# A change to a kernel

A Trainium2 kernel in raw Bass. Each change is traced through the code before it is run; then its result is given, and at the end why.

## The inputs

From the reference program:

~~~python
D_MODEL = 1024
BATCH = 1
SEQ = 256
DEPTH = 2
GRID_W = 64
ROPE_THETA = 10000.0
NORM_EPS = 1e-6
Q_BLOCK = 128
GDN_HEADS = 4
GDN_DK = 128
GDN_DV = 128
GDN_CONV = 5
GDN_CHUNK = 64
DIFF_HEADS = 4
DIFF_DQK = 64
DIFF_DV = 2 * DIFF_DQK
GQA_HEADS = 8
GQA_KV = 2
GQA_DH = 64
N_BRANCH = 3
GDN_W = GDN_HEADS * GDN_DV
DIFF_W = DIFF_HEADS * DIFF_DV
GQA_W = GQA_HEADS * GQA_DH
GDN_QKV = GDN_HEADS * (2 * GDN_DK + GDN_DV)
IN_SIZES = (
    GDN_QKV,
    GDN_W,
    2 * GDN_HEADS,
    2 * GDN_HEADS,
    DIFF_HEADS * 2 * DIFF_DQK,
    DIFF_HEADS * 2 * DIFF_DQK,
    DIFF_W,
    GQA_HEADS * GQA_DH,
    GQA_KV * GQA_DH,
    GQA_KV * GQA_DH,
    N_BRANCH * D_MODEL,
)
IN_COLS = sum(IN_SIZES)
N_GROUPS = 4
EXPERTS_PER_GROUP = 8
N_EXPERTS = N_GROUPS * EXPERTS_PER_GROUP
TOPK = 2
EXPERT_FF = 512
MOE_BLOCK = 256
kernel_name = 'hybrid_gdn_diff_axialgqa_hiermoe_encoder'
~~~

The reference program's inputs, by name, type and shape:

~~~text
x: float32 [1, 256, 1024]
attn_norm_w: float32 [2, 1024]
w_in: float32 [2, 1024, 7440]
gdn_conv_w: float32 [2, 5, 1536]
gdn_a_log: float32 [2, 2, 4]
gdn_dt_bias: float32 [2, 2, 4]
gdn_norm_w: float32 [2, 128]
diff_lambda: float32 [2, 4, 64]
diff_norm_w: float32 [2, 128]
gqa_q_norm_w: float32 [2, 64]
gqa_k_norm_w: float32 [2, 64]
w_branch_a: float32 [2, 512, 1024]
w_branch_b: float32 [2, 512, 1024]
w_branch_c: float32 [2, 512, 1024]
w_out: float32 [2, 1024, 1024]
ffn_norm_w: float32 [2, 1024]
router_group_w: float32 [2, 1024, 4]
router_group_b: float32 [2, 4]
router_expert_w: float32 [2, 1024, 32]
router_expert_b: float32 [2, 32]
expert_w_gate: float32 [2, 32, 1024, 512]
expert_w_up: float32 [2, 32, 1024, 512]
expert_w_down: float32 [2, 32, 512, 1024]
final_norm_w: float32 [1024]
~~~

## The kernel

This version passes the check below. Parts that the changes do not touch are left out, as marked.

~~~python
import concourse.bass as bass
from concourse import mybir
from contextlib import ExitStack
import math
F32 = mybir.dt.float32
F32R = mybir.dt.float32r
I32 = mybir.dt.int32
ALU = mybir.AluOpType
ACT = mybir.ActivationFunctionType
AX = mybir.AxisListType
P = 128
D_MODEL = 1024
SEQ = 256
NT = SEQ // P
KC = D_MODEL // P
EPS = 1e-6
HEADS = 4
# ... lines 18 to 22 left out
FF = 512
CAP = 32
ROUNDS = SEQ // CAP
SETS = 3
# ... lines 27 to 29 left out
C_Q, C_Z, C_BA, C_DQ, C_DK, C_DV, C_CQ, C_CKV, C_GATE = 0, 1536, 2048, 2064, 2576, 3088, 3600, 4112, 4368
RING = 6
# ... lines 32 to 34 left out
U_OUT = 18
N_FIXED = 20
K_IDENT, K_ONES, K_UF, K_UB, K_SF, K_SB = (128 * n for n in range(6))
K_LEVEL0 = 768
K_LEVEL = K_LEVEL0 + 2 * 128
K_COSD = K_LEVEL + 2 * LEVELS * 64
K_SIND, K_COSG, K_SING = K_COSD + 128, K_COSD + 256, K_COSD + 384
# ... lines 42 to 49 stand in the diff
    import numpy as np
    c = np.zeros((P, K_ALL), np.float32)
    r, j = np.arange(P)[:, None], np.arange(P)[None, :]
    c[:, K_IDENT:K_IDENT + P] = r == j
    c[:, K_ONES:K_ONES + P] = 1
# ... lines 55 to 58 left out
    for n in range(LEVELS):
        s = 1 << n
        m = (r // (2 * s) == j // (2 * s)) & (r % (2 * s) >= s) & (j % (2 * s) < s)
        for d, mask in enumerate((m, m.T)):
            cols = (np.arange(P) >> n & 1) == d
# ... lines 64 to 66 left out
    def rope(pos, dim):
        inv = np.float32(1.0) / np.power(np.float32(10000.0), np.arange(0, dim, 2, dtype=np.float32) / np.float32(dim))
        ang = pos.astype(np.float32)[:, None] * inv[None, :].astype(np.float32)
        cos, sin = np.cos(ang), np.sin(ang)
        return np.concatenate([cos, cos], 1), np.concatenate([-sin, sin], 1)
    pos = np.arange(SEQ)
# ... lines 73 to 75 left out
    for at, t in ((K_COSD, cd), (K_SIND, sd), (K_COSG, np.concatenate([cr, cc], 1)), (K_SING, np.concatenate([sr, sc], 1))):
        c[:, at:at + 128] = t.reshape(NT, P, 64).transpose(1, 0, 2).reshape(P, 128)
    c[:, K_IOTA:K_IOTA + SEQ] = np.arange(SEQ)
    for l in range(2):
        init = 0.8 - 0.6 * math.exp(-0.3 * l)
        c[:, K_LAM + 2 * l] = init
# ... lines 82 to 89 stand in the diff
def encoder_trunk(nc, x, attn_norm_w, w_in, gdn_conv_w, gdn_a_log, gdn_dt_bias, gdn_norm_w, diff_lambda, diff_norm_w,
                  gqa_q_norm_w, gqa_k_norm_w, w_branch_a, w_branch_b, w_branch_c, w_out, ffn_norm_w, router_group_w,
                  router_group_b, router_expert_w, router_expert_b, expert_w_gate, expert_w_up, expert_w_down,
                  final_norm_w, consts, out):
    depth = w_in.shape[0]
# ... lines 95 to 102 left out
    ring = sb("ring", RING * 4096)
    x_sb = sb("x_sb", NT * D_MODEL)
    hT = sb("hT", KC * SEQ)
    xn = sb("xn", NT * D_MODEL)
    cst = sb("cst", K_ALL)
    arena = sb("arena", 16160)
# ... lines 109 to 111 left out
    ps = [top.enter_context(nc.psum_tensor(f"ps{i}", [P, 512], F32)) for i in range(8)]
    def view(t, at, *dims):
        n = math.prod(dims)
        v = t[:, at:at + n]
        if len(dims) == 1:
            return v
        names = "abcd"[:len(dims)]
        return v.rearrange(f"p ({' '.join(names)}) -> p {' '.join(names)}", **dict(zip(names, dims)))
    ident = cst[:, K_IDENT:K_IDENT + P]
    ones = cst[:, K_ONES:K_ONES + P]
    cum = [cst[:, K_UF:K_UF + P], cst[:, K_UB:K_UB + P]]
    strict = [cst[:, K_SF:K_SF + P], cst[:, K_SB:K_SB + P]]
    def level0(direction):
        return cst[:, K_LEVEL0 + direction * P:K_LEVEL0 + (direction + 1) * P]
    def level(direction, n):
        return cst[:, K_LEVEL + (direction * LEVELS + n) * 64:K_LEVEL + (direction * LEVELS + n + 1) * 64]
    X = view(x_sb, 0, NT, D_MODEL)
    HT = view(hT, 0, KC, SEQ)
    XN = view(xn, 0, NT, D_MODEL)
# ... lines 131 to 152 left out
    ss, rstd = tiny(NT), tiny(NT)
# ... lines 154 to 199 left out
    QT, KT = view(arena, 8960, HEADS, SEQ), view(arena, 9984, HEADS, SEQ)
# ... lines 201 to 220 left out
    w_lo = [rounded(f"w_low{n}", "ring", n * 4096, 4096) for n in range(RING)]
    yT_hi = [rounded(f"yT_high{n}", "arena", 1024 * n, HEADS, SEQ) for n in range(3)]
    yT_lo = [rounded(f"yT_low{n}", "arena", at, HEADS, SEQ) for n, at in enumerate((3072, 11040, 15136))]
    merged = view(arena, 13088, NT, D_MODEL)
    ysq, ysq_a = view(arena, 11040, 1024), view(arena, 15136, 1024)
    sel = view(arena, 0, NT, CAP)
# ... lines 227 to 237 stand in the diff
    def slot(u):
        return ring[:, (u % RING) * 4096:(u % RING + 1) * 4096]
    def expert_slot(n):
        return slot(n) if n < RING else view(arena, 3872 + (n - RING) * 4096, 4096)
    def unit8(u):
        return slot(u).rearrange("p (c n) -> p c n", c=8)
    def bcast(ap, shape):
        return ap.broadcast_to(shape)
    names = {}
    def sem(name):
        names[name] = top.enter_context(nc.semaphore(name))
# ... lines 249 to 258 stand in the diff
        eng.wait_ge(landed[u % RING], 16 * (u // RING + 1))
    def load_unit(sp, l, u):
        if u >= RING:
            sp.wait_ge(*used_at[u - RING])
        cols = {U_DQ: C_DQ, U_DK: C_DK, U_DV: C_DV, U_CQ: C_CQ, U_GQ: C_Q, U_GK: C_Q + 512, U_GV: C_Q + 1024, U_Z: C_Z}
        for k, b in enumerate(ORDER):
            cols[U_GATE0[k]] = C_GATE + b * D_MODEL
            cols[U_GATE1[k]] = C_GATE + b * D_MODEL + 512
        if u in U_BRANCH:
            w = (w_branch_a, w_branch_b, w_branch_c)[ORDER[U_BRANCH.index(u)]]
            src = w[bass.ds(l, 1)].rearrange("o (c p) n -> p (o c) n", p=P)
            dst = slot(u).rearrange("p (c n) -> p c n", c=4)
        elif u == U_CKV:
            src = w_in[bass.ds(l, 1), :, C_CKV:C_CKV + 256].rearrange("o (p c) n -> p (o c) n", c=KC)
            dst = unit8(u)[:, :, 0:256]
        elif u >= U_OUT:
            n = u - U_OUT
            src = w_out[bass.ds(l, 1), :, n * 512:(n + 1) * 512].rearrange("o (p c) n -> p (o c) n", c=KC)
            dst = unit8(u)
        else:
            src = w_in[bass.ds(l, 1), :, cols[u]:cols[u] + 512].rearrange("o (p c) n -> p (o c) n", c=KC)
            dst = unit8(u)
        sp.dma_start(dst, src).then_inc(landed[u % RING], 16)
    def last_unit(n):
        return max(u for u in range(N_FIXED) if u % RING == n)
    def load_expert(sp, l, e, n):
        if n % 3 < 2:
# ... lines 286 to 292 stand in the diff
    def chain(eng, s):
        count = [0]
        def link(ins):
            count[0] += 1
            ins.then_inc(s, 1)
# ... lines 298 to 307 left out
    def roots(pool, asked, given, args):
        for n, a in enumerate(args):
            pool.wait_ge(asked, n + 1)
            half = cst[:, K_HALF:K_HALF + math.prod(a.shape[1:])]
# ... lines 312 to 314 left out
    def norm_act(act, done):
        for t in range(NT):
            act.activation(junk[:, t], X[:, t], ACT.Square, accum_out=ss[:, t:t + 1]).then_inc(done, 1)
    def norm_dve(v, squares, root, xn_ready):
        ask, got = root
        v.wait_ge(squares, NT)
# ... lines 321 to 333 stand in the diff
        for j in (0, 2):
            act.wait_ge(turned, j + 1)
            for c in (2 * j, 2 * j + 1):
                ins = act.activation(HT[:, c], banks[j][:, (c % 2) * SEQ:(c % 2 + 1) * SEQ], ACT.Copy,
                                     scale=1.0 if gain is None else gain[:, c:c + 1])
            ins.then_inc(done, 1)
    def scaled_dve(v, turned, gain, done, banks):
        for j in (1, 3):
            v.wait_ge(turned, j + 1)
            for c in (2 * j, 2 * j + 1):
                src = banks[j][:, (c % 2) * SEQ:(c % 2 + 1) * SEQ]
                if gain is None:
                    ins = v.tensor_copy(HT[:, c], src)
                else:
                    ins = v.tensor_scalar(HT[:, c], src, gain[:, c:c + 1], None, ALU.mult)
            ins.then_inc(done, 1)
    s_x, s_cst = (top.enter_context(nc.semaphore(n)) for n in ("x_landed", "constants_landed"))
    with nc.Block() as block:
        @block.sync
        def _(sp):
            sp.dma_start(X, x.rearrange("b (t p) d -> p (b t) d", p=P)).then_inc(s_x, 16)
            sp.dma_start(cst[:, :], consts).then_inc(s_cst, 16)
    with nc.Fori(0, depth) as l:
        a_squares, a_asked, a_root, a_xn, a_turned, a_done = sem("a_squares"), sem("a_root_asked"), sem("a_root"), sem("a_xn"), sem("a_turned"), sem("a_done")
        a_par, a_late, a_convt = sem("a_params"), sem("a_late_params"), sem("a_convT")
        with nc.Block() as block:
            @block.sync
            def _(sp):
# ... lines 362 to 381 left out
                for dst, src in early:
                    sp.dma_start(dst, src).then_inc(a_par, 16)
                for u in range(2):
                    load_unit(sp, l, u)
                for dst, src in late:
                    sp.dma_start(dst, src).then_inc(a_late, 16)
# ... lines 388 to 405 left out
            def _(pool):
                pool.wait_ge(s_cst, 16)
                roots(pool, a_asked, a_root, [rstd])
# ... lines 409 to 411 left out
            def _(pe):
                pe.wait_ge(s_cst, 16)
                transpose_pe(pe, XN, a_xn, a_turned, ps[0:4])
                pe.wait_ge(a_par, 16 * 5)
                pe.transpose(ps[4][:, 0:60], convrows[0:60], ident[0:60, 0:60]).then_inc(a_convt, 1)
        b_hh, b_hl, b_hi, b_lo, b_used = (sem("b_" + n) for n in ("hT_high", "hT_low", "w_high", "w_low", "w_used"))
        b_free, b_rope, b_turned, b_out = sem("b_free"), sem("b_rope"), sem("b_turned"), sem("b_out")
        b_chain, b_sq, b_ba, b_asked, b_root = sem("b_chain"), sem("b_squares"), sem("b_ba"), sem("b_root_asked"), sem("b_root")
# ... lines 420 to 426 left out
        with nc.Block() as block:
# ... lines 428 to 433 left out
            def _(pe):
                def heads(i):
# ... lines 436 to 438 left out
                    for j in range(2 if items[i][0] == U_CKV else HEADS):
                        ins = pe.transpose(ps[4 + i % 2][:, j * P:(j + 1) * P], rope_b[:, i % 2, j * P:(j + 1) * P], ident)
                    ins.then_inc(b_turned, 1)
                for q, (u, c, cols) in enumerate(chunks):
# ... lines 443 to 449 left out
                    for t in range(NT):
                        bank, tok = ps[(2 * n + t) % 4][:, 0:cols], slice(t * P, (t + 1) * P)
                        pe.matmul(bank, b_HT_hi[:, c, tok], w, start=(c == 0), stop=False)
                        pe.matmul(bank, b_HT_hi[:, c, tok], w_low, start=False, stop=False)
                        ins = pe.matmul(bank, b_HT_lo[:, c, tok], w, start=False, stop=(c == KC - 1))
# ... lines 455 to 465 left out
            def _(act):
# ... lines 467 to 472 left out
                def heads_out(i):
# ... lines 474 to 477 left out
                    act.activation(dst[:, :, t * P:(t + 1) * P],
                                   ps[4 + i % 2][:, 0:nh * P].rearrange("p (j q) -> p j q", j=nh), ACT.Copy).then_inc(b_out, 1)
                for q, (u, c, cols) in enumerate(chunks):
                    n = q // KC
                    if q < 4:
                        act.activation(b_HT_hi[:, 2 * q:2 * q + 2], HT[:, 2 * q:2 * q + 2], ACT.Copy).then_inc(b_hh, 1)
# ... lines 484 to 487 left out
                    act.activation(b_w_hi[:, q % 4, 0:cols], unit8(u)[:, c, 0:cols], ACT.Copy).then_inc(b_hi, 1)
# ... lines 489 to 497 left out
                for t in range(NT):
                    act.wait_ge(*product_done(roped + t))
                    act.activation(dv[:, t], ps[(roped + t) % 4][:, :], ACT.Copy)
            @block.vector
            def _(v):
                link = chain(v, b_chain)
                ask, got = root_asker(v, b_asked, b_root)
                def rope(i):
                    u, t = items[i]
                    src = ps[i % 4]
# ... lines 508 to 511 left out
                    if u in (U_DQ, U_DK):
                        cos = cst[:, K_COSD + t * 64:K_COSD + (t + 1) * 64]
                        sin = cst[:, K_SIND + t * 64:K_SIND + (t + 1) * 64]
                        s4 = src[:, :].rearrange("p (h a d) -> p h a d", a=2, d=32)
# ... lines 516 to 519 left out
                        v.tensor_tensor(ra.rearrange("p (h d) -> p h d", d=64), src[:, :].rearrange("p (h d) -> p h d", d=64),
# ... lines 521 to 523 left out
                    else:
                        nh = 8 if u == U_CQ else 2
                        w = qn_w if u == U_CQ else kn_w
                        cos = cst[:, K_COSG + t * 64:K_COSG + (t + 1) * 64]
                        sin = cst[:, K_SING + t * 64:K_SING + (t + 1) * 64]
                        qw = gqn[:, i % 2, 0:nh * 64]
                        v.wait_ge(b_sq, i + 1)
                        v.tensor_tensor(qw.rearrange("p (h d) -> p h d", d=64), src[:, 0:nh * 64].rearrange("p (h d) -> p h d", d=64),
                                        bcast(w.unsqueeze(1), [P, nh, 64]), ALU.mult)
                        if u == U_CKV:
                            v.tensor_copy(cv[:, t], src[:, 128:256])
                        link(v.tensor_reduce(hss[:, 0:nh], squares[:, i % 2, 0:nh * 64].rearrange("p (h d) -> p h d", d=64), AX.X, ALU.add))
# ... lines 536 to 574 left out
        c_score, c_max, c_exp, c_prob = sem("c_scores"), sem("c_max"), sem("c_exp"), sem("c_probs")
        c_turned, c_pT, c_pv, c_y, c_chain = (sem("c_" + n) for n in ("turned", "probsT", "pv", "y", "chain"))
        d_fill, d_empty, d_conv, d_silu, d_sq, d_norm = (sem("d_" + n) for n in ("fill", "empty", "conv", "silu", "squares", "norm"))
        d_asked, d_root = sem("d_root_asked"), sem("d_root")
        g_dve, g_act = sem("g_dve"), sem("g_act")
# ... lines 580 to 589 left out
        with nc.Block() as block:
# ... lines 591 to 595 left out
            def _(pe):
                def scores(s):
                    if s >= 2:
                        pe.wait_ge(c_exp, s - 1)
                    for m in range(2):
                        half = slice(64 * m, 64 * m + 64)
# ... lines 602 to 606 left out
                def turn(s, m, f):
                    pe.wait_ge(c_prob, s + 1)
                    if f:
                        pe.wait_ge(c_pT, f)
                    for t in range(NT):
                        for kt in range(NT):
                            ins = pe.transpose(ps[4][:, kt * SEQ + t * P:kt * SEQ + (t + 1) * P],
                                               probs[:, s % 2, m, t, kt * P:(kt + 1) * P], ident)
                    ins.then_inc(c_turned, 1)
# ... lines 616 to 628 left out
                def fill(kind, g, w):
                    f = fills_at[kind, g, w]
                    bank = ps[6 + f % 2]
                    if f >= 2:
                        pe.wait_ge(d_empty, f - 1)
                    if kind == "proj":
                        if w == 0:
                            unit_landed(pe, U_GQ + g)
                        for h in (2 * w, 2 * w + 1):
                            for c in range(KC):
                                ins = pe.matmul(bank[:, (h % 2) * SEQ:(h % 2 + 1) * SEQ],
                                                unit8(U_GQ + g)[:, c, h * DH:(h + 1) * DH], HT[:, c],
                                                start=(c == 0), stop=(c == KC - 1))
                    elif kind == "tok":
                        pe.wait_ge(d_silu, g + 1)
                        for h in range(HEADS):
                            ins = pe.transpose(bank[:, h * DH:(h + 1) * DH], conv[:, g % 2, h, w * P:(w + 1) * P], ident)
                    else:
                        pe.wait_ge(d_norm, g + 1)
                        for h in range(HEADS):
                            ins = pe.transpose(bank[:, h * P:(h + 1) * P], tok[g][:, w, h], ident)
# ... lines 650 to 653 left out
                for s in range(STEPS):
                    for piece in pieces[s]:
                        fill(*piece)
                    for m in range(1 if s < 4 else 2):
                        turn(s, m, first_fill[s] + m)
# ... lines 659 to 665 left out
            def _(act):
# ... lines 667 to 684 left out
                def empty(kind, g, w):
                    f = fills_at[kind, g, w]
                    act.wait_ge(d_fill, f + 1)
                    bank = ps[6 + f % 2]
                    if kind == "proj":
                        if g == 2 and w == 0:
                            act.wait_ge(d_conv, 2)
                        dst, src = pad[:, g % 2, 2 * w:2 * w + 2, 2:2 + SEQ], bank[:, :].rearrange("p (h t) -> p h t", h=2)
                    elif kind == "tok":
                        dst, src = tok[g][:, w], bank[:, :].rearrange("p (h d) -> p h d", h=HEADS)
                    else:
                        if g == 0 and w == 0:
                            act.wait_ge(d_conv, 6)
                        dst, src = (QT, KT)[g][:, :, w * P:(w + 1) * P], bank[:, :].rearrange("p (h t) -> p h t", h=HEADS)
                    act.activation(dst, src, ACT.Copy).then_inc(d_empty, 1)
                def silu(g):
                    act.wait_ge(d_conv, 2 * g + 2)
                    act.activation(conv[:, g % 2], conv[:, g % 2], ACT.Silu).then_inc(d_silu, 1)
# ... lines 703 to 709 left out
                for s in range(STEPS):
# ... lines 711 to 714 left out
                    if s in silu_early:
                        silu(silu_early[s])
                    for m in range(1 if s < 4 else 2):
# ... lines 718 to 721 left out
                        act.activation(probsT[:, f % 2].rearrange("p k q -> p (k q)"), ps[4][:, :], ACT.Copy).then_inc(c_pT, 1)
# ... lines 723 to 727 left out
            def _(v):
# ... lines 729 to 758 left out
                def convolve(g, w):
# ... lines 760 to 762 left out
                    for k in range(TAPS):
                        for h in (2 * w, 2 * w + 1):
                            cw = convw[:, k * 12 + g * HEADS + h:k * 12 + g * HEADS + h + 1]
                            src = pad[:, g % 2, h, k:k + SEQ]
# ... lines 767 to 823 left out
        e_gc, e_gcc, e_gr, e_kk, e_d, e_e, e_m = (sem("e_" + n) for n in ("gc", "gc_copied", "gc_rows", "kk", "diff", "exp", "masked"))
        e_lt, e_y, e_ym, e_z, e_upd, e_chain = (sem("e_" + n) for n in ("lt", "y", "ym", "z", "updated", "chain"))
        e_u, e_v, e_kd, e_s, e_sc, e_ks, e_r, e_o, e_small, e_int = (
            sem("e_" + n) for n in ("u", "v", "kd", "s", "s_copied", "ks", "r", "o", "small", "qk_masked"))
        ybank = [ps[1], ps[2], ps[3], ps[4]]
        zbank, tbank = [ps[5], ps[6]], [ps[7], ps[0]]
        e_t, e_dt = sem("e_inverse_turned"), sem("e_dt")
# ... lines 831 to 841 left out
        with nc.Block() as block:
            @block.tensor
            def _(pe):
                def turn_inverse(k):
# ... lines 846 to 849 left out
                    for h in range(HEADS):
                        ins = pe.transpose(tbank[G % 2][:, h * P:(h + 1) * P], DI[:, G, h], ident)
# ... lines 852 to 872 left out
                for G in range(4):
                    pe.wait_ge(e_lt, G + 1)
                    for h in range(HEADS):
                        ins = pe.transpose(ybank[G][:, h * P:(h + 1) * P], LT[:, G, h], ident)
# ... lines 877 to 935 left out
            def _(act):
# ... lines 937 to 942 left out
                for k in range(4 * LEVELS):
                    act.wait_ge(e_t, k + 1)
                    act.activation(DT[:, k % 4], heads3(tbank[k % 2]), ACT.Copy).then_inc(e_dt, 1)
                for d in range(2):
                    act.wait_ge(e_s, d + 1)
                    act.activation(S1[:, d], heads3(ps[3 + d]), ACT.Copy).then_inc(e_sc, 1)
# ... lines 949 to 959 left out
            def _(v):
                link = chain(v, e_chain)
# ... lines 962 to 979 left out
                for G in range(4):
# ... lines 981 to 984 left out
                    v.tensor_tensor(DI[:, G], all_heads(ident), E[:, G], ALU.subtract).then_inc(e_upd, 1)
# ... lines 986 to 1022 left out
        f_hh, f_hl, f_hi, f_lo, f_used = (sem("f_" + n) for n in ("hT_high", "hT_low", "w_high", "w_low", "w_used"))
        f_sq, f_yn, f_on, f_zs, f_ya, f_t, f_yh, f_yl, f_sig, f_m, f_chain = (
            sem("f_" + n) for n in ("squares", "y_normed", "o_normed", "z_silu", "ya", "turned", "yT_high", "yT_low", "gates", "merged", "chain"))
        f_asked, f_root = sem("f_root_asked"), sem("f_root")
        streamed = [U_Z] + [u for k in range(3) for u in (U_GATE0[k], U_BRANCH[k], U_GATE1[k])]
        chunks = [(u, j) for u in streamed for j in range(8)]
        ended = {u: 8 * n + 7 for n, u in enumerate(streamed)}
        used_at.update({u: (f_used, q + 1) for u, q in ended.items()})
# ... lines 1031 to 1035 left out
        with nc.Block() as block:
# ... lines 1037 to 1044 left out
            def _(pe):
                def turn(src, banks):
                    for h in range(HEADS):
                        for t in range(NT):
                            ins = pe.transpose(banks[h // 2][:, (h % 2) * SEQ + t * P:(h % 2) * SEQ + (t + 1) * P],
                                               src[:, t, h * P:(h + 1) * P], ident)
                    ins.then_inc(f_t, 1)
                def product(u):
                    for j in range(8):
                        q = ended[u] - 7 + j
# ... lines 1055 to 1066 left out
                        for t in range(NT):
                            tok = slice(t * P, (t + 1) * P)
# ... lines 1069 to 1073 left out
                turn(yc, yT_banks[2])
                product(U_Z)
                pe.wait_ge(f_yn, 1)
                turn(yb, yT_banks[1])
                for k in range(3):
# ... lines 1079 to 1081 left out
                    if k == 0:
                        pe.wait_ge(f_ya, 1)
                        pe.wait_ge(f_yl, 2)
                        turn(oa.rearrange("p t h e -> p t (h e)"), yT_banks[0])
# ... lines 1086 to 1096 left out
            def _(act):
                def high(y):
                    n = ORDER.index(y)
                    act.wait_ge(f_t, n + 1)
                    for j in range(2):
                        ins = act.activation(yT_hi[y][:, 2 * j:2 * j + 2].rearrange("p h t -> p (h t)"), yT_banks[y][j][:, :],
                                             ACT.Copy, scale=gains[y])
                    ins.then_inc(f_yh, 1)
                def gates(k, n):
                    act.wait_ge(f_used, ended[(U_GATE0, U_GATE1)[n][k]] + 1)
# ... lines 1107 to 1111 left out
                def silu_z():
                    act.wait_ge(f_used, ended[U_Z] + 1)
                    for t in range(NT):
                        act.activation(zs[:, t], ps[t][:, :], ACT.Silu).then_inc(f_zs, 1)
# ... lines 1116 to 1118 left out
                follows = {3: [(squares,), (high, 2)], ended[U_Z] + 3: [(silu_z,)], ended[U_Z] + 4: [(high, 1)], ended[U_GATE0[0]] + 4: [(high, 0)]}
                for k in range(3):
                    for n in range(2):
                        follows.setdefault(ended[(U_GATE0, U_GATE1)[n][k]] + 3, []).append((gates, k, n))
                for q, (u, j) in enumerate(chunks):
                    if q < 4:
                        act.activation(HT_hi[:, 2 * q:2 * q + 2], HT[:, 2 * q:2 * q + 2], ACT.Copy).then_inc(f_hh, 1)
# ... lines 1126 to 1129 left out
                    act.activation(w_hi[:, q % 4], chunk(u, j), ACT.Copy).then_inc(f_hi, 1)
# ... lines 1131 to 1134 left out
            def _(v):
                link = chain(v, f_chain)
                ask, got = root_asker(v, f_asked, f_root)
                def low(y):
                    n = ORDER.index(y)
                    v.wait_ge(f_yh, n + 1)
                    for j in range(2):
                        part = slice(2 * j, 2 * j + 2)
                        ins = v.scalar_tensor_tensor(yT_lo[y][:, part].rearrange("p h t -> p (h t)"), yT_banks[y][j][:, :], gains[y],
                                                     yT_hi[y][:, part].rearrange("p h t -> p (h t)"), ALU.mult, ALU.subtract)
                    ins.then_inc(f_yl, 1)
                def norm_root():
                    v.wait_ge(f_sq, 2)
                    v.tensor_reduce(yss[:, 0:8], ysq.rearrange("p (g e) -> p g e", e=DH), AX.X, ALU.add)
                    link(v.tensor_reduce(yss[:, 8:16], ysq_a.rearrange("p (g e) -> p g e", e=DH), AX.X, ALU.add))
                    ask(v.tensor_scalar(yrs, yss, 1.0 / DH, EPS, ALU.mult, ALU.add))
                    v.tensor_tensor(ndl, n_diff, cst[:, bass.ds(l * 2 + (K_LAM + 1), 1)], ALU.mult)
# ... lines 1152 to 1162 left out
                def merge(k, n):
                    v.wait_ge(f_used, ended[U_BRANCH[k]] + 1 - (4 if n == 0 else 0))
# ... lines 1165 to 1173 left out
                follows = {4: [(norm_root,)], 6: [(norm_b,)], 7: [(low, 2)], ended[U_Z] + 4: [(gated_a,)], ended[U_Z] + 5: [(low, 1)],
                           ended[U_GATE0[0]] + 5: [(low, 0)]}
                for k in range(3):
                    follows.setdefault(ended[U_BRANCH[k]] - 1, []).append((merge, k, 0))
                    follows.setdefault(ended[U_GATE1[k]] + 4, []).append((merge, k, 1))
# ... lines 1179 to 1192 left out
        h_t, h_mh, h_ml, h_hi, h_lo, h_used, h_x, h_sq, h_xn, h_turned, h_done, h_chain = (
            sem("h_" + n) for n in ("turned", "merged_high", "merged_low", "w_high", "w_low", "w_used", "residual", "squares", "xn", "turned2", "hT", "chain"))
        h_asked, h_root = sem("h_root_asked"), sem("h_root")
        used_at.update({U_OUT + n: (h_used, KC * (n + 1)) for n in range(2)})
        chunks = [(U_OUT + n, c) for n in range(2) for c in range(KC)]
        h_r, h_gm, h_ge, h_e1, h_ev, h_a, h_pos = (sem("h_" + n) for n in ("router", "group_max", "group_exp", "pair", "pair_exp", "assigned", "pos"))
        with nc.Block() as block:
# ... lines 1200 to 1209 left out
            def _(pe):
                for c in range(KC):
                    for t in range(NT):
                        ins = pe.transpose(ps[c // 2][:, (c % 2) * SEQ + t * P:(c % 2) * SEQ + (t + 1) * P],
                                           merged[:, t].rearrange("p (f c) -> p c f", c=KC)[:, c], ident)
                    if c % 2:
                        ins.then_inc(h_t, 1)
                for q, (u, c) in enumerate(chunks):
                    pe.wait_ge(h_ml, c // 2 + 1)
                    pe.wait_ge(h_lo, q + 1)
                    w, w_low = o_w_hi[:, q % 3], w_lo[u % RING][:, c * 512:(c + 1) * 512]
                    for t in range(NT):
                        bank, tok = ps[4 + 2 * (u - U_OUT) + t][:, :], slice(t * P, (t + 1) * P)
                        pe.matmul(bank, mergedT_hi[:, c, tok], w, start=(c == 0), stop=False)
                        pe.matmul(bank, mergedT_hi[:, c, tok], w_low, start=False, stop=False)
                        ins = pe.matmul(bank, mergedT_lo[:, c, tok], w, start=False, stop=(c == KC - 1))
                    ins.then_inc(h_used, 1)
                for n in range(2):
                    for t in range(NT):
                        pe.wait_ge(h_x, 2 * n + t + 1)
                        pe.matmul(ps[2 * t + n][:, :], ident, X[:, t, n * 512:(n + 1) * 512], start=True, stop=True)
                transpose_pe(pe, XN, h_xn, h_turned, ps[4:8])
                pe.wait_ge(h_done, 4)
                for t in range(NT):
                    for c in range(KC):
                        ins = pe.matmul(ps[4][:, t * 36:(t + 1) * 36], HT[:, c, t * P:(t + 1) * P], rw[:, c], start=(c == 0), stop=(c == KC - 1))
                ins.then_inc(h_r, 1)
                pe.wait_ge(h_a, 1)
                pe.matmul(ps[5][:, 0:32], strict[0], assigned[:, 0], start=True, stop=True)
# ... lines 1239 to 1243 left out
            def _(act):
                for q, (u, c) in enumerate(chunks):
                    if q < 4:
                        act.wait_ge(h_t, q + 1)
                        act.activation(mergedT_hi[:, 2 * q:2 * q + 2].rearrange("p c t -> p (c t)"), ps[q][:, :], ACT.Copy).then_inc(h_mh, 1)
# ... lines 1249 to 1252 left out
                    act.activation(o_w_hi[:, q % 3], unit8(u)[:, c], ACT.Copy).then_inc(h_hi, 1)
                act.wait_ge(h_x, 4)
# ... lines 1255 to 1263 left out
            def _(v):
                link = chain(v, h_chain)
# ... lines 1266 to 1274 left out
                for n in range(2):
                    v.wait_ge(h_used, KC * (n + 1))
                    for t in range(NT):
                        dst = X[:, t, n * 512:(n + 1) * 512]
                        v.tensor_tensor(dst, dst, ps[4 + 2 * n + t][:, :], ALU.add).then_inc(h_x, 1)
# ... lines 1280 to 1292 left out
                for t in range(NT):
                    ins = v.tensor_scalar(goh[:, t], cst[:, K_IOTA:K_IOTA + 8], idxf[:, t, 0:1], None, ALU.is_equal)
# ... lines 1295 to 1309 left out
                for t in range(NT):
                    v.tensor_scalar(hot0[:, t], cst[:, K_IOTA:K_IOTA + N_EXPERTS], idxf[:, t, 0:1], None, ALU.is_equal)
                    ins = v.tensor_scalar(hot1[:, t], cst[:, K_IOTA:K_IOTA + N_EXPERTS], idxf[:, t, 1:2], None, ALU.is_equal)
# ... lines 1313 to 1330 left out
                link(v.tensor_tensor(over, bcast(ps[5][:, 64:96].unsqueeze(2), [P, N_EXPERTS, 8]),
                                     bcast(cst[:, K_THR:K_THR + 8].unsqueeze(1), [P, N_EXPERTS, 8]), ALU.is_gt))
                link(v.tensor_reduce(nbf[:, :], over, AX.X, ALU.add))
                v.tensor_copy(nbi[:, :], nbf[:, :])
            @block.gpsimd
# ... lines 1336 to 1342 stand in the diff
            def of_expert(i, k):
                n = eng.value_load(nbi[0:1, bass.ds(i * SETS + k, 1)], min_val=1, max_val=ROUNDS)
                with eng.Fori(0, n) as r:
                    body(eng.snap(J), i, k, r)
                    eng.reg_add(J, J, 1)
            with eng.Fori(0, N_EXPERTS // SETS) as i:
                for k in range(SETS):
                    of_expert(i, k)
            for k in range(N_EXPERTS % SETS):
                of_expert(N_EXPERTS // SETS, k)
            eng.free_register(J)
# ... lines 1354 to 1361 stand in the diff
                        pool.sem_clear(names[name])
            @block.sync
            def _(sp):
                ended = sp.alloc_register("jobs_ended")
                sp.reg_mov(ended, 0)
                def refill(i, k):
                    n = sp.value_load(nbi[0:1, bass.ds(i * SETS + k, 1)], min_val=1, max_val=ROUNDS)
                    sp.reg_add(ended, ended, n)
# ... lines 1370 to 1376 stand in the diff
                        refill(i, k)
                for k in range(N_EXPERTS % SETS):
                    refill(N_EXPERTS // SETS - 1, k)
                sp.free_register(ended)
            @block.tensor
            def _(pe):
                def gather(J):
# ... lines 1384 to 1391 stand in the diff
                    pe.wait_ge(m_rows, J)
# ... lines 1393 to 1433 stand in the diff
                gather(1)
                pe.wait_ge(m_jobs, 1)
                for n in range(2):
                    ins = pe.transpose(bank_c[0:1, 256 + n * P:256 + (n + 1) * P], jf[:, n:n + 1], ident)
                ins.then_inc(m_jobs_turned, 1)
# ... lines 1439 to 1458 stand in the diff
                    act.activation(X[:, t, 0:512], ps[2 * t][:, :], ACT.Copy)
            @block.vector
            def _(v):
                def select(e, r):
# ... lines 1463 to 1471 stand in the diff
                                    ALU.mult).then_inc(m_xg, 1)
                select(0, 0)
                index = cst[:, K_INDEX:K_INDEX + 1]
                link = chain(v, m_chain)
                link(v.tensor_tensor_scan(jend, cst[:, K_ONES:K_ONES + N_EXPERTS], nbf, 0.0, ALU.mult, ALU.add))
                v.tensor_scalar(jcmp[:, 0], jend, index, None, ALU.is_le)
                link(v.tensor_tensor(jstart, jend, nbf, ALU.subtract))
                link(v.scalar_tensor_tensor(jcmp[:, 1], jstart, index, jstart, ALU.is_le, ALU.mult))
                link(v.tensor_reduce(jf[:, 0:1], jcmp[:, 0], AX.X, ALU.add))
                v.tensor_scalar(jf[:, 0:1], jf[:, 0:1], float(N_EXPERTS - 1), None, ALU.min)
# ... lines 1482 to 1487 stand in the diff
                def job(J, i, k, r):
                    e = i * SETS + k
                    for t in range(NT):
                        v.tensor_scalar(selw[:, t], bcast(cst[:, bass.ds(r * CAP + K_IOTA, CAP)].unsqueeze(1), [P, 4, CAP]),
                                        posn[:, t, bass.ds(e, 1)], weight[:, t, bass.ds(e, 1)], ALU.is_equal, ALU.mult)
# ... lines 1493 to 1506 stand in the diff
                for t in range(NT):
                    v.tensor_copy(X[:, t, 512:1024], ps[2 * t + 1][:, :])
    z_sq, z_asked, z_root, z_w, z_out, z_y = (top.enter_context(nc.semaphore("z_" + n)) for n in ("squares", "root_asked", "root", "gain", "stored", "y"))
    with nc.Block() as block:
        @block.sync
        def _(sp):
            sp.dma_start(fw, final_norm_w.rearrange("(o d) -> o d", o=1).broadcast_to([P, D_MODEL])).then_inc(z_w, 16)
            for t in range(NT):
                sp.wait_ge(z_y, t + 1)
# ... lines 1516 to 1518 left out
        def _(pool):
            roots(pool, z_asked, z_root, [rstd])
# ... lines 1521 to 1524 left out
        def _(v):
            ask, got = root_asker(v, z_asked, z_root)
            v.wait_ge(z_sq, NT)
            ask(v.tensor_scalar(rstd, ss, 1.0 / D_MODEL, EPS, ALU.mult, ALU.add))
            got()
            v.wait_ge(z_w, 16)
            for t in range(NT):
                v.scalar_tensor_tensor(fin[:, t], X[:, t], rstd[:, t:t + 1], fw, ALU.mult, ALU.mult).then_inc(z_y, 1)
    top.close()
_INS = ['x', 'attn_norm_w', 'w_in', 'gdn_conv_w', 'gdn_a_log', 'gdn_dt_bias', 'gdn_norm_w', 'diff_lambda', 'diff_norm_w',
        'gqa_q_norm_w', 'gqa_k_norm_w', 'w_branch_a', 'w_branch_b', 'w_branch_c', 'w_out', 'ffn_norm_w', 'router_group_w',
        'router_group_b', 'router_expert_w', 'router_expert_b', 'expert_w_gate', 'expert_w_up', 'expert_w_down',
        'final_norm_w']
_OUTS = [((1, SEQ, D_MODEL), 'float32')]
# ... lines 1539 to 1559 left out
~~~

## The check

Each version is built for the chip and then run in the instruction-level simulator with its race detector on. The run must end, and the outputs must be finite and agree with the reference within bounds. A version can fail by a data race, a semaphore race, a deadlock, NaN or inf, wrong values, a read of memory that it has not written, or a refusal by the build. The simulator fills memory that was never written with NaN and refuses most reads of bytes that still belong to an earlier tile.

## Change 1, to the kernel above

~~~diff
--- before.py
+++ after.py
@@ -42,8 +42,7 @@
 K_IOTA = K_COSD + 512
 K_LAM = K_IOTA + SEQ
 K_THR = K_LAM + 4
-K_FOLD = K_THR + 8
-K_HALF = K_FOLD + 64
+K_HALF = K_THR + 8
 K_INDEX = K_HALF + 16
 K_ALL = K_INDEX + 1
 def shape_constants():
@@ -82,8 +81,6 @@
         c[:, K_LAM + 2 * l + 1] = 1.0 - init
     c[:, K_THR:K_THR + ROUNDS] = CAP * np.arange(ROUNDS)
     c[:, K_THR] = -1
-    m = np.arange(64)[None, :]
-    c[:, K_FOLD:K_FOLD + 64] = (r % 32 == m % 32) & ((r >= 64) == (m >= 32))
     c[:, K_HALF:K_HALF + 16] = -0.5
     c[:, K_INDEX] = np.arange(P)
     return c
@@ -227,11 +224,9 @@
     selw = view(arena, 64, NT, 4, CAP)
     selwT = view(arena, 320, NT, P)
     xg = view(arena, 576, KC, CAP)
-    gu = view(arena, 832, FF)
-    sg = view(arena, 1344, 4, CAP)
-    hid = view(arena, 1472, 4, CAP)
-    ymoe = view(arena, 1600, D_MODEL)
-    rows = view(arena, 2624, 256)
+    sg, hid, hidT = view(arena, 832, P), view(arena, 960, P), view(arena, 1088, 4, CAP)
+    ymoe = view(arena, 1216, 256)
+    rows = view(arena, 1472, 256)
     junk = view(arena, 0, NT, D_MODEL)
     fin = view(arena, 0, NT, D_MODEL)
     fw = view(arena, 2048, D_MODEL)
@@ -249,10 +244,10 @@
         return names[name]
     landed = [sem(f"unit_landed{n}") for n in range(RING)]
     used_at = {}
-    (m_sel, m_gathered, m_rows, m_turned, m_xg, m_tw, m_selwT, m_gu, m_p, m_fold, m_sg, m_hid,
-     m_d0, m_d1, m_y0, m_y1, m_end, m_scattered, m_chain, m_jobs, m_jobs_turned) = (
-        sem("m_" + n) for n in ("selected", "gathered", "rows_copied", "rows_turned", "xg", "selw_turned", "selwT", "gate_up", "gate_up_copied", "folded",
-                                "silu", "hidden", "down0", "down1", "y0", "y1", "end", "scattered", "chain", "jobs", "jobs_turned"))
+    (m_sel, m_gathered, m_rows, m_turned, m_xg, m_tw, m_selwT, m_gu, m_sg, m_hid, m_hid_turned, m_hidT, m_down, m_y,
+     m_end, m_scattered, m_chain, m_jobs, m_jobs_turned) = (
+        sem("m_" + n) for n in ("selected", "gathered", "rows_copied", "rows_turned", "xg", "selw_turned", "selwT", "gate_up", "silu",
+                                "hidden", "hidden_turned", "hiddenT", "down", "y", "end", "scattered", "chain", "jobs", "jobs_turned"))
     m_land = [sem(f"expert_landed{n}") for n in range(3 * SETS)]
     expert_sems = [name for name in names if name.startswith(("m_", "expert_landed"))]
     def unit_landed(eng, u):
@@ -286,7 +281,7 @@
             w = (expert_w_gate, expert_w_up)[n % 3].rearrange("l e (p c) f -> (l e) p c f", c=KC)
             dst = expert_slot(n).rearrange("p (o c f) -> p o c f", o=1, c=KC)
         else:
-            w = expert_w_down.rearrange("l e (p c) d -> (l e) p c d", c=4)
+            w = expert_w_down.rearrange("l e (c p) d -> (l e) p c d", c=4)
             dst = expert_slot(n).rearrange("p (o c d) -> p o c d", o=1, c=4)
         src = w[bass.ds(l * N_EXPERTS + e, 1)].rearrange("o p c f -> p o c f")
         sp.dma_start(dst, src).then_inc(m_land[n], 16)
@@ -321,13 +316,14 @@
         ask(v.tensor_scalar(rstd, ss, 1.0 / D_MODEL, EPS, ALU.mult, ALU.add))
         got()
         for t in range(NT):
-            v.tensor_scalar(XN[:, t], X[:, t], rstd[:, t:t + 1], None, ALU.mult).then_inc(xn_ready, 1)
+            v.tensor_scalar(XN[:, t].rearrange("p (c f) -> p c f", c=KC), X[:, t].rearrange("p (f c) -> p c f", c=KC),
+                            rstd[:, t:t + 1], None, ALU.mult).then_inc(xn_ready, 1)
     def transpose_pe(pe, src, ready, turned, banks):
         pe.wait_ge(ready, NT)
         for c in range(KC):
             for t in range(NT):
                 ins = pe.transpose(banks[c // 2][:, (c % 2) * SEQ + t * P:(c % 2) * SEQ + (t + 1) * P],
-                                   src[:, t].rearrange("p (f c) -> p c f", c=KC)[:, c], ident)
+                                   src[:, t, c * P:(c + 1) * P], ident)
             if c % 2:
                 ins.then_inc(turned, 1)
     def scaled_act(act, turned, gain, done, banks):
@@ -1336,7 +1332,10 @@
             def _(pool):
                 roots(pool, h_asked, h_root, [rstd])
         bank_a, bank_b, bank_c, bank_d = ps[4:8]
-        wg, wu, wd = [[expert_slot(3 * k + n) for k in range(SETS)] for n in range(3)]
+        wd = [expert_slot(3 * k + 2).rearrange("p (c n) -> p c n", c=4) for k in range(SETS)]
+        def gate_up(k):
+            pair = ring[:, 3 * k * 4096:(3 * k + 2) * 4096] if k < 2 else view(arena, 3872, 8192)
+            return pair.rearrange("p (u c g f) -> p u c g f", u=2, c=KC, g=4)
         def jobs(eng, body):
             J = eng.alloc_register("jobs")
             eng.reg_mov(J, 1)
@@ -1354,8 +1353,7 @@
         with nc.Block() as block:
             @block.gpsimd
             def _(pool):
-                pool.memset(ymoe[:, 0:512], 0.0).then_inc(m_y0, 1)
-                pool.memset(ymoe[:, 512:1024], 0.0).then_inc(m_y1, 1)
+                pool.memset(ymoe, 0.0).then_inc(m_y, 1)
                 pool.memset(selwT, 0.0).then_inc(m_selwT, 1)
                 for name in names:
                     if name not in expert_sems:
@@ -1370,7 +1368,7 @@
                     sp.wait_ge(m_gu, sp.snap(ended))
                     for n in range(2):
                         load_expert(sp, l, (i + 1) * SETS + k, 3 * k + n)
-                    sp.wait_ge(m_d1, sp.snap(ended))
+                    sp.wait_ge(m_down, sp.snap(ended))
                     load_expert(sp, l, (i + 1) * SETS + k, 3 * k + 2)
                 with sp.Fori(0, N_EXPERTS // SETS - 1) as i:
                     for k in range(SETS):
@@ -1384,8 +1382,7 @@
                     pe.wait_ge(m_sel, J)
                     for t in range(NT):
                         for g in range(4):
-                            ins = pe.matmul(bank_a[32 * g:32 * g + 32, 0:256], sel[:, t],
-                                            XN[:, t].rearrange("p (f c) -> p c f", c=KC)[:, 2 * g:2 * g + 2],
+                            ins = pe.matmul(bank_a[32 * g:32 * g + 32, 0:256], sel[:, t], XN[:, t, g * 256:(g + 1) * 256],
                                             start=(t == 0), stop=(t == NT - 1))
                     ins.then_inc(m_gathered, 1)
                 def turn(J):
@@ -1393,41 +1390,37 @@
                     for h in range(2):
                         ins = pe.transpose(bank_a[:, 256 + h * P:256 + (h + 1) * P], rows[:, h * P:(h + 1) * P], ident)
                     ins.then_inc(m_turned, 1)
-                def scatter(J):
-                    pe.wait_ge(m_selwT, J)
-                    for n, s in ((0, m_y0), (1, m_y1)):
-                        pe.wait_ge(s, J)
-                        for t in range(NT):
-                            pe.matmul(ps[2 * t + n][:, :], selwT[:, t], ymoe[:, n * 512:(n + 1) * 512], start=False, stop=True,
-                                      skip_group_check=True)
+                def scatter():
+                    for q, t in ((0, 0), (2, 0), (1, 1), (3, 1), (1, 0), (3, 0), (0, 1), (2, 1)):
+                        part = slice(32 * q, 32 * q + 32)
+                        ins = pe.matmul(ps[2 * t + q // 2][:, q % 2 * 256:(q % 2 + 1) * 256], selwT[part, t], ymoe[part],
+                                        start=False, stop=True, skip_group_check=True)
+                    return ins
                 def job(J, i, k, r):
                     pe.wait_ge(m_xg, J)
                     landing = i * 16 + 16 if isinstance(i, int) else pe.snap(i * 16 + 16)
                     pe.wait_ge(m_land[3 * k], landing)
                     pe.wait_ge(m_land[3 * k + 1], landing)
-                    for kk in range(4):
+                    w = gate_up(k)
+                    for c in range(KC):
                         for g in range(4):
-                            c = 4 * (g % 2) + kk
-                            w = (wg if g < 2 else wu)[k].rearrange("p (c n) -> p c n", c=KC)
-                            ins = pe.matmul(bank_b[32 * g:32 * g + 32, :], xg[:, c], w[:, c], start=(kk == 0), stop=(kk == 3))
+                            ins = pe.matmul(bank_b[32 * g:32 * g + 32, 0:256].rearrange("p (u f) -> p u f", u=2), xg[:, c], w[:, :, c, g],
+                                            start=(c == 0), stop=(c == KC - 1))
                     ins.then_inc(m_gu, 1)
-                    pe.wait_ge(m_y1, J)
                     gather(pe.snap(J + 1))
-                    pe.wait_ge(m_p, J)
                     pe.wait_ge(m_selwT, J)
+                    pe.wait_ge(m_y, J)
+                    scatter()
+                    pe.wait_ge(m_hid, J)
+                    pe.transpose(bank_c[:, 0:P], hid, ident).then_inc(m_hid_turned, 1)
+                    turn(pe.snap(J + 1))
+                    pe.wait_ge(m_hidT, J)
+                    pe.wait_ge(m_land[3 * k + 2], landing)
                     for c in range(4):
-                        ins = pe.matmul(bank_c[:, c * 64:(c + 1) * 64], gu.rearrange("p (f c) -> p c f", c=4)[:, c],
-                                        cst[:, K_FOLD:K_FOLD + 64], start=True, stop=True)
-                    ins.then_inc(m_fold, 1)
-                    turn(pe.snap(J + 1))
-                    scatter(J)
-                    pe.wait_ge(m_hid, J)
-                    pe.wait_ge(m_land[3 * k + 2], landing)
-                    w = wd[k].rearrange("p (c n) -> p c n", c=4)
-                    for n, bank, s in ((0, bank_d, m_d0), (1, bank_a, m_d1)):
-                        for g in range(4):
-                            ins = pe.matmul(bank[32 * g:32 * g + 32, :], hid[:, g], w[:, g, n * 512:(n + 1) * 512], start=True, stop=True)
-                        ins.then_inc(s, 1)
+                        for q in range(4):
+                            ins = pe.matmul(bank_d[32 * q:32 * q + 32, 0:256], hidT[:, c], wd[k][:, c, q * 256:(q + 1) * 256],
+                                            start=(c == 0), stop=(c == 3))
+                    ins.then_inc(m_down, 1)
                     for t in range(NT):
                         ins = pe.transpose(bank_c[:, 256 + t * P:256 + (t + 1) * P], selw[:, t].rearrange("p g s -> p (g s)"), ident)
                     ins.then_inc(m_tw, 1)
@@ -1439,20 +1432,16 @@
                 turn(1)
                 jobs(pe, job)
                 pe.wait_ge(m_end, 1)
-                scatter_last = [(m, n) for n in range(2) for m in range(NT)]
-                for t, n in scatter_last:
-                    ins = pe.matmul(ps[2 * t + n][:, :], selwT[:, t], ymoe[:, n * 512:(n + 1) * 512], start=False, stop=True,
-                                    skip_group_check=True)
-                ins.then_inc(m_scattered, 1)
+                scatter().then_inc(m_scattered, 1)
             @block.scalar
             def _(act):
                 def job(J, i, k, r):
                     act.wait_ge(m_gu, J)
-                    act.activation(gu, bank_b[:, :], ACT.Copy).then_inc(m_p, 1)
-                    act.wait_ge(m_fold, J)
-                    act.activation(sg, bank_c[:, 0:256].rearrange("p (c x s) -> p c x s", c=4, x=2)[:, :, 0], ACT.Silu).then_inc(m_sg, 1)
-                    act.wait_ge(m_d0, J)
-                    act.activation(ymoe[:, 0:512], bank_d[:, :], ACT.Copy).then_inc(m_y0, 1)
+                    act.activation(sg, bank_b[:, 0:P], ACT.Silu).then_inc(m_sg, 1)
+                    act.wait_ge(m_hid_turned, J)
+                    act.activation(hidT.rearrange("p c s -> p (c s)"), bank_c[:, 0:P], ACT.Copy).then_inc(m_hidT, 1)
+                    act.wait_ge(m_down, J)
+                    act.activation(ymoe, bank_d[:, 0:256], ACT.Copy).then_inc(m_y, 1)
                 jobs(act, job)
                 act.wait_ge(m_scattered, 1)
                 for t in range(NT):
@@ -1463,9 +1452,10 @@
                     for t in range(NT):
                         ins = v.tensor_scalar(sel[:, t], cst[:, bass.ds(r * CAP + K_IOTA, CAP)], posn[:, t, bass.ds(e, 1)], None, ALU.is_equal)
                     ins.then_inc(m_sel, 1)
-                def gained(J):
+                def rows_out(J):
                     v.wait_ge(m_gathered, J)
                     v.tensor_copy(rows, bank_a[:, 0:256]).then_inc(m_rows, 1)
+                def gained(J):
                     v.wait_ge(m_turned, J)
                     v.tensor_tensor(xg.rearrange("p (g h) s -> p h g s", h=2), bank_a[:, 256:512].rearrange("p (h g s) -> p h g s", h=2, g=4),
                                     bcast(g_ffn.rearrange("p (g h) -> p h g", h=2).unsqueeze(3), [P, 2, 4, CAP]),
@@ -1482,6 +1472,7 @@
                 link(v.tensor_reduce(jf[:, 1:2], jcmp[:, 1], AX.X, ALU.max))
                 link(v.tensor_tensor(jf[:, 1:2], index, jf[:, 1:2], ALU.subtract))
                 v.tensor_scalar(jf[:, 1:2], jf[:, 1:2], float(ROUNDS - 1), None, ALU.min).then_inc(m_jobs, 1)
+                rows_out(1)
                 gained(1)
                 v.wait_ge(m_jobs_turned, 1)
                 link(v.tensor_copy(jobtab[0:1], bank_c[0:1, 256:512].rearrange("p (a j) -> p a j", a=2)[:, :, 0:JOBS]))
@@ -1493,14 +1484,13 @@
                     e_next = v.value_load(jobtab[0:1, 0, bass.ds(J, 1)], min_val=0, max_val=N_EXPERTS - 1)
                     r_next = v.value_load(jobtab[0:1, 1, bass.ds(J, 1)], min_val=0, max_val=ROUNDS - 1)
                     select(e_next, r_next)
+                    rows_out(v.snap(J + 1))
+                    v.wait_ge(m_sg, J)
+                    v.tensor_tensor(hid, bank_b[:, P:2 * P], sg, ALU.mult).then_inc(m_hid, 1)
                     gained(v.snap(J + 1))
-                    v.wait_ge(m_sg, J)
-                    v.tensor_tensor(hid, bank_c[:, 0:256].rearrange("p (c x s) -> p c x s", c=4, x=2)[:, :, 1], sg, ALU.mult).then_inc(m_hid, 1)
-                    v.wait_ge(m_d1, J)
-                    v.tensor_copy(ymoe[:, 512:1024], bank_a[:, :]).then_inc(m_y1, 1)
                     v.wait_ge(m_tw, J)
                     v.tensor_copy(selwT.rearrange("p t q -> p (t q)"), bank_c[:, 256:512]).then_inc(m_selwT, 1)
-                    v.wait_ge(m_y0, v.snap(J + 1))
+                    v.wait_ge(m_y, v.snap(J + 1))
                 jobs(v, job)
                 v.drain().then_inc(m_end, 1)
                 v.wait_ge(m_scattered, 1)
~~~

### Trace

1. The hunks, in order.
- Constants: K_FOLD goes, K_HALF moves to K_THR + 8, and the fold matrix goes.
- Arena: `sg` 832, `hid` 960, `hidT` 1088, `ymoe` 1216 (256 wide), `rows` 1472.
- Semaphores: m_p, m_fold, m_d0/m_d1 and m_y0/m_y1 go; m_hid_turned, m_hidT, m_down and m_y come.
- `load_expert`: down rows become "(c p)".
- `norm_dve`/`transpose_pe`: XN is stored chunk-major.
- `gate_up(k)` joins two slots; the pool memsets and the refill wait change.
- PE: gather, row-tiled scatter, gate/up over 8 chunks in bank_b, hid transpose into bank_c, down in bank_d.
- ACT and DVE follow; `rows_out` is split from `gained`.

2. Constants and arena. K_THR takes ROUNDS = 256/32 = 8 columns, so K_HALF after 8 does not overlap. The printed uses of the fold matrix leave with the fold matmuls. `xg` ends at 576+256 = 832; then sg to 960, hid to 1088, hidT to 1216, ymoe to 1472, rows to 1728. The third gate slot begins at 3872. Nothing printed overlaps, and the old area reached 2880, so the new one is a subset.

3. XN order. Does every reader see the new layout? `X[:, t].rearrange("p (f c) -> p c f")` puts feature 8f+c at column 128c+f. The transpose takes `c*P:(c+1)*P`, the same values as the old strided view. Gather takes `g*256:(g+1)*256`, chunks 2g and 2g+1, as the old slice `2 * g:2 * g + 2` did. `merged` has its own PE transposes and is not permuted. Input and output counts are both 8×128 with a [P,1] scalar. Closed.

4. Gate/up weights. k=0 gives ring slots 0 and 1, k=1 slots 3 and 4, k=2 `view(arena, 3872, 8192)`, which is `expert_slot(6)` and `expert_slot(7)`. The size 2·8·4·128 = 8192 fits. Each slot is loaded as (c, 512), so FF index = 128g+f. `w[:, :, c, g]` is [128, 2, 128], and the output [32, 2, 128] starts at partition 32g. Weight rows are "(p c)", so partition p of chunk c is feature 8p+c, which `xg[:, c]` holds. All 8 chunks are now summed, so no folding is needed.
Do four interleaved starts in one bank clear each other? The Trainium skill states that the clear covers a bank times the written 32-partition quadrants, and each g owns one quadrant. Closed.

5. Hidden and down. bank_b columns 0:128 are gate, 128:256 up. `hid[32g+s, f]` transposes to `[f, 32g+s]`, which `hidT` reads as c=g. Down partition p of chunk c is row 128c+p, matching the new load "(c p)". Output `bank_d[32q:32q+32, 0:256]` holds columns q·256 onwards, so `ymoe[32q+s]` holds that part. The hid product has one PSUM and one SBUF input, which is legal. The DMA to the down slot keeps partitions in dim 0.

6. Scatter values. `selw` is `[P, 4, CAP]` from a broadcast, so selwT holds the same 32 rows four times. Part q multiplies `selwT[part, t]` by `ymoe[part]` and adds into ps[2t+q//2], half q%2: model columns q·256 to q·256+256. Both operands start at the same partition, 0, 32, 64 or 96, legal row tiles. The bits of ps[0..3] were set by the identity matmuls with start=True over all 512 columns, and later transposes use ps[4:8], so start=False adds.

7. Do different row tiles hit one bank at once? The order is ps0 (row tile 0), ps1 (2), ps2 (1), ps3 (3), ps0 (1), ps1 (3), ps2 (0), ps3 (2). The first four use four distinct banks. The fifth shares ps0 with the first but shares row tile 1 with the third, so it must stream after the third. The Trainium skill states that matmuls start and end in program order, so the third's end follows the first's. The sixth and second are separated likewise by the fourth (row tile 3); the seventh (row tile 0) follows the first and fifth, and the fifth follows the third, its bank's earlier user; the eighth (row tile 2) follows the sixth, which follows the fourth. The order spaces every pair. The skill also warns that software must keep row tiles of one bank apart; this order does so by the streaming argument, with no semaphore, which leaves a small residual risk.

8. Startup. DVE selects (m_sel 1), later raises m_jobs, then `rows_out(1)` waits m_gathered 1. PE gathers, waits m_jobs 1, turns the job table, then `turn(1)` waits m_rows 1. `gained(1)` waits m_turned 1. No cycle. `jobtab` is copied out of bank_c before job 1's hid on the DVE, and PE writes bank_c only after m_hid 1.

9. Job 1. PE: m_xg 1, gate/up, m_gu 1; gather(2) needs m_sel 2, which DVE gives before any wait on this job's later work. Scatter needs m_selwT 1 and m_y 1, both from pool memsets, adding zeros. ACT: silu, m_sg 1. DVE: rows_out(2), then hid, m_hid 1. PE transposes hid, then turn(2) finds m_rows 2. ACT copies hidT; PE does down, m_down 1, then turns selw, m_tw 1. DVE: gained(2), selwT (m_selwT 2), waits m_y 2, which ACT gives. It ends.

10. Middle job J, reuse of buffers.
- bank_b: rewritten at J+1 after PE passed m_hid J; DVE's hid itself follows m_sg J, so both readers are done and never read together.
- bank_a low: gather(J+1) follows m_xg J, and `gained(J)` follows `rows_out(J)`, which PE also met through m_rows J. High half: read by gained(J), closed by m_xg J.
- bank_c: hid transpose follows m_selwT J (copy of job J-1) and m_hidT J-1; the selw transpose follows m_hidT J. No reader shares the bank with a write.
- bank_d: down J follows m_y J, ACT's copy of job J-1.
- sel: select(J+1) follows m_gathered J. rows: rows_out(J+1) follows m_turned J. xg: gained(J+1) waits m_turned J+1, issued after gate/up J.
- sg: ACT's J+1 write waits m_gu J+1, after m_hid J. hid: the next write follows m_tw J, after the transpose.
- hidT: ACT's J+1 write waits m_hid_turned J+1, after down J.
- ymoe: ACT waits m_down J, after scatter J. selwT: DVE waits m_tw J, after scatter J.
The PE cases rest on matmuls completing in program order.

11. Two incrementers. m_y gets pool's 1, then ACT's; ACT's first follows m_down 1, which follows PE's wait for pool's increment. m_selwT is ordered the same way through m_tw. Refill waits m_gu and m_down at the job total; each rises once per job. The clear list is built by name prefix; the clearing lines for those are left out, but the new names carry the prefix.

12. Last. DVE leaves the loop after m_y J+1, drains, raises m_end; PE's last scatter sees the final ymoe and selwT. Its last matmul raises m_scattered, after which ACT reads ps[0], ps[2] and DVE ps[1], ps[3]. DVE snaps J+1 once more than before in each body; how registers for snaps are held is not printed.

13. Weighing: every count and layout closes. The riskiest access is the row-tiled scatter into shared banks, closed by the line `for q, t in ((0, 0), (2, 0), (1, 1), (3, 1), ...)`. The forecast is a pass.

Verdict before the run: it passes the check (chance of passing: 84 in 100).

### Result

The version failed with a data race.

~~~text
PsumBankConflict: PSUM bank conflict (core 0): PE WRITE(ps0) and the earlier PE WRITE(ps0) both use PSUM bank 0, partitions 0-31, and nothing orders them: the earlier instruction is PE instruction #1686 and engine PE is only synchronized with PE instructions through #1645. PSUM collision: two Tensor Engine matmuls from different row tiles (stationary operands at SBUF partitions 0 and 32, tiling mode 32x128) write the same PSUM bank quadrant (partitions 0-127 and 0-127) without ordering. The PE array runs different row tiles of one tiling mode concurrently; on trn2 this is NRT error 1004 (PSUM_COLLISION) at 4 or more fp32 columns per matmul and silently wrong sums at 1-2 columns.
Prior Instruction I-4668 :  PE Matmult wait:S[m_y]>=R[PE_PE_jobs_snap_4614] out=[dt.float32@ps0_set:[[512, 128], [1, 256]]] in=[dt.float32@arena_set+1216:[[16160, 32], [1, 256]], dt.float32@arena_set+320:[[16160, 32], [1, 128]]] start_tensor_calc=False stop_tensor_calc=True tile_size=(32, 128) tile_position=(0, 0) 
Current Instruction I-4672 :  PE Matmult out=[dt.float32@ps0_set+256:[[512, 128], [1, 256]]] in=[dt.float32@arena_set+518336:[[16160, 32], [1, 256]], dt.float32@arena_set+517440:[[16160, 32], [1, 128]]] start_tensor_calc=False stop_tensor_calc=True tile_size=(32, 128) tile_position=(32, 0) 
~~~

## Trying a fix

Step 7 saw that the first and fifth matmuls of `scatter` share ps0, but closed the pair by a streaming argument. The message refuses it: the first (I-4668) has operands at partition 0 and writes columns 0:256; the fifth (I-4672) has them at partition 32 (518336 = 32*16160 + 1216) and writes from column 256. Only queue order separates them, and row tiles run concurrently. The layout `ps[2 * t + q // 2]` sets this off, and each of ps0 to ps3 gets two row tiles the same way, also in the last scatter. A repair needs one row tile per bank: bank q holds model part q for both t. The seed must then fill each bank with one start=True matmul, since a second start would clear the first half's bits. The copies back to X must follow. Semaphore waits inside `scatter` would serialize the row tiles and need a count of their own.

~~~diff
--- before.py
+++ after.py
@@ -1221,8 +1221,7 @@
                         ins = pe.matmul(bank, mergedT_lo[:, c, tok], w, start=False, stop=(c == KC - 1))
                     ins.then_inc(h_used, 1)
-                for n in range(2):
-                    for t in range(NT):
-                        pe.wait_ge(h_x, 2 * n + t + 1)
-                        pe.matmul(ps[2 * t + n][:, :], ident, X[:, t, n * 512:(n + 1) * 512], start=True, stop=True)
+                pe.wait_ge(h_x, 4)
+                for q in range(4):
+                    pe.matmul(ps[q][:, :].rearrange("p (t n) -> p t n", t=NT), ident, X[:, :, q * 256:(q + 1) * 256], start=True, stop=True)
                 transpose_pe(pe, XN, h_xn, h_turned, ps[4:8])
                 pe.wait_ge(h_done, 4)
@@ -1394,5 +1393,5 @@
                     for q, t in ((0, 0), (2, 0), (1, 1), (3, 1), (1, 0), (3, 0), (0, 1), (2, 1)):
                         part = slice(32 * q, 32 * q + 32)
-                        ins = pe.matmul(ps[2 * t + q // 2][:, q % 2 * 256:(q % 2 + 1) * 256], selwT[part, t], ymoe[part],
+                        ins = pe.matmul(ps[q][:, t * 256:(t + 1) * 256], selwT[part, t], ymoe[part],
                                         start=False, stop=True, skip_group_check=True)
                     return ins
@@ -1446,5 +1445,6 @@
                 act.wait_ge(m_scattered, 1)
                 for t in range(NT):
-                    act.activation(X[:, t, 0:512], ps[2 * t][:, :], ACT.Copy)
+                    for q in range(2):
+                        act.activation(X[:, t, q * 256:(q + 1) * 256], ps[q][:, t * 256:(t + 1) * 256], ACT.Copy)
             @block.vector
             def _(v):
@@ -1496,5 +1496,6 @@
                 v.wait_ge(m_scattered, 1)
                 for t in range(NT):
-                    v.tensor_copy(X[:, t, 512:1024], ps[2 * t + 1][:, :])
+                    for q in range(2, 4):
+                        v.tensor_copy(X[:, t, q * 256:(q + 1) * 256], ps[q][:, t * 256:(t + 1) * 256])
     z_sq, z_asked, z_root, z_w, z_out, z_y = (top.enter_context(nc.semaphore("z_" + n)) for n in ("squares", "root_asked", "root", "gain", "stored", "y"))
     with nc.Block() as block:
~~~

Row tile q now writes only ps[q], in every job and in the last scatter, so no two row tiles share a bank. One 512-column seed sets all the bits of a bank. The wait for h_x 4 hangs nothing, because both h_used counts are raised earlier on PE. At the end ACT reads ps0 and ps1, DVE ps2 and ps3. What remains is a left-out use of ps0 to ps3, or a second fault hidden behind the first; both seem unlikely. Chance of passing: 86 in 100.

The patched version passed the check.

The run confirms one row tile per bank, the `ps[q]` seeds and the copies; no hunk was tested alone, and the patched version was not run on a chip. The patch cures the fault and keeps the row-tiled scatter. `pe.wait_ge(h_x, 4)` is more order than needed: seeds 0 and 1 need 2. "Semaphore waits inside `scatter` would serialize the row tiles" goes too far: the first four tuples use four banks and could still overlap. Such waits would also be a repair, so one row tile per bank is not the only one. Nor must one matmul seed a whole bank: after a start=True seed of one half, a start=False seed of the other half, with `skip_group_check=True` as in `scatter`, would find its bits clear, overwrite there and set them.

## Why change 1 failed

The rule comes from the Trainium skill's page on PSUM: different row tiles may not access one bank at the same time, the hardware does not prevent it, and software must synchronize them. Disjoint columns do not help. Before the change `scatter(J)` multiplied the whole `selwT[:, t]`, all 128 partitions, so no two row tiles existed and queue order was enough.

The skill measured error 1004 at four or more fp32 columns per matmul, and these write 256. A collision takes two accesses at the same time; whether matmuls spaced four apart overlap on a chip was not run.

The trace in hindsight. Step 7 went wrong. It found the hazard and quoted the warning, then closed it with "The order spaces every pair" and "must stream after the third". Program order of matmuls is what the Trainium skill's tensor engine page states, but the same page has tiles overlap, with starts about 4 ns apart, so a start in order does not wait for the earlier end. That the fifth matmul waits for the third because they share a row tile is a scheduling inference, not a synchronization.

The printed lines sufficed: (0, 0) and (1, 0) both give `ps[0]` with operands at partitions 0 and 32, and no wait stands inside `scatter()`. Step 13 named the right access, but took the tuple order as its closing line. The patched version keeps that tuple order and passes, because each part now has a bank of its own; the seeds and the copies follow that layout.

To carry over. When a change slices a matmul's contraction into row tiles, list the PSUM bank that each row tile writes; two row tiles of one tiling mode must not write one bank and quadrant without synchronization, and the race detector does not take other matmuls placed between them as synchronization.
